# A change to a kernel

A Trainium2 kernel in raw Bass. Each change is traced through the code before it is run; then its result is given, and at the end why.

## The inputs

From the reference program:

~~~python
D_MODEL = 1024
BATCH = 1
SEQ = 512
DEPTH = 2
N_META = 16
EPS = 1e-6
A_HEADS = 4
A_WIDTH = D_MODEL
A_HEAD_DIM = A_WIDTH // A_HEADS
A_CHUNK = 64
B_WIDTH = D_MODEL
B_BLOCKS = 8
B_BLOCK_DIM = B_WIDTH // B_BLOCKS
B_CONV = 4
LRU_C = 8.0
C_HEADS = D_MODEL // 128
C_QK_DIM = D_MODEL // (2 * C_HEADS)
C_V_DIM = 2 * C_QK_DIM
ROT_DIM = C_QK_DIM // 4
ROPE_THETA = 500000.0
Q_BLOCK = 128
D_FF = 4 * D_MODEL
N_AB = (DEPTH + 1) // 2
N_C = DEPTH // 2
AB_SPLITS = [A_WIDTH, A_WIDTH, A_WIDTH, A_WIDTH, A_HEADS, A_HEADS, B_WIDTH, B_WIDTH]
AB_IN = sum(AB_SPLITS)
C_SPLITS = [C_HEADS * 2 * C_QK_DIM, C_HEADS * 2 * C_QK_DIM, C_HEADS * C_V_DIM]
C_IN = sum(C_SPLITS)
HEAD_DIM = 64
N_EVEN = (DEPTH + 1) // 2
N_ODD = DEPTH // 2
NORM_EPS = 1e-6
D_FF_2 = ((8 * D_MODEL // 3 + 255) // 256) * 256
POOL_WINDOWS = (2, 4, 8, 16)
POOL_GROUPS = len(POOL_WINDOWS)
POOL_WIDTH = D_MODEL // 4
POOL_GC = POOL_WIDTH // POOL_GROUPS
ATTN_Q_HEADS = (3 * D_MODEL // 4) // HEAD_DIM
def setup_inputs(seed=0):
    out = dict(first_inputs(seed))
    for name, value in second_inputs(seed + 1).items():
        if name != "x":
            out[name + "_2"] = value
    return out
def setup_inputs(seed=0):
    import zlib
    import numpy as np
    out = dict(_drawn_inputs(seed))
    spreads = {}
    factors = {'lru_b_r': 64.0,
     'lru_b_i': 52.262,
     'ev_sink_2': 8.0,
     'cv_dw_b_2': 6.577,
     'cv_ln_g_2': 4.577,
     'cv_ln_b_2': 26.56,
     'ssm_conv_b_2': 3.775,
     'ssm_D_2': 10.31,
     'ssm_norm_w_2': 5.222}
    for name, (base, spread) in spreads.items():
        noise = np.random.default_rng([zlib.crc32(name.encode()), seed]).standard_normal(out[name].shape)
        drawn = base * np.exp(spread * noise) if base else spread * noise
        out[name] = jnp.asarray(drawn.astype(out[name].dtype))
    for name, factor in factors.items():
        out[name] = (out[name] * factor).astype(out[name].dtype)
    return out
~~~

## The kernel

This version passes the check below. Parts that the changes do not touch are left out, as marked.

~~~python
import math
from contextlib import ExitStack
import numpy as np
import concourse.bass as bass
from concourse import mybir
P = 128
D = 1024
DT = D // P
META = 16
SEQ = 512
T1 = META + SEQ
T2 = SEQ
A_HEADS, A_DIM = 4, 256
# ... lines 14 to 16 left out
C_HEADS, C_QK, C_V = 8, 64, 128
# ... lines 18 to 29 left out
EPS = 1e-6
BIG = 1e30
CHUNKS = {}
def _plan():
# ... lines 34 to 36 left out
        CHUNKS[name] = n
# ... lines 38 to 46 left out
    for p, f in enumerate(FF1_PARTS):
        take(f"mlp1_up{p}", f)
        take(f"mlp1_down{p}", 8)
    def ffn(i):
        for p, f in enumerate(FF2_PARTS):
# ... lines 52 to 61 left out
    CHUNKS["end"] = n
_plan()
N_CHUNKS = CHUNKS["end"]
VEC = {}
def _vecs():
    n = 0
    for name, cols in (("norm_mix", 16), ("norm_mlp", 16), ("norm_final", 8), ("mlstm_norm", 8), ("conv_w", 32),
# ... lines 69 to 73 left out
        n += cols
    VEC["end"] = n
_vecs()
NORMS = {}
def _norms():
    q = base = 0
    order = [("ln", 4), ("ssm", 8)]
    for name, size in order:
        NORMS[name] = (q, base, size)
        q += 1
# ... lines 84 to 90 stand in the diff
    ctx = ExitStack()
    with ctx:
        def sb(name, shape, dt=f32):
            return ctx.enter_context(nc.sbuf_tensor(name, shape, dt))
# ... lines 95 to 100 left out
        YH, YL = sb("y_hi", [P, DT, T1], f32r), sb("y_lo", [P, DT, T1], f32r)
# ... lines 102 to 104 left out
        WH, WL = sb("w_hi", [P, 2, DT * P], f32r), sb("w_lo", [P, 2, DT * P], f32r)
        ident = sb("ident", [P, P])
# ... lines 107 to 111 left out
        V = sb("vecs_sb", [P, VEC["end"]])
        PW = sb("pool_w_sb", [P, 2, P])
        ROPE = sb("rope_sb", [P, 2, T1])
        SM = sb("small", [P, 64])
        ident_b, mask_b = sb("ident_bf16", [P, P], mybir.dt.bfloat16), sb("mask_bf16", [P, P], mybir.dt.bfloat16)
        C_SUM = sb("c_sums", [P, 34])
        COL = sb("columns", [P, 144])
        RS = sb("scale", [P, T1])
# ... lines 120 to 130 left out
        def area(at, tiles, width=T1):
            return AR[:, at * T1:at * T1 + tiles * width].rearrange("p (f t) -> p f t", t=width)
        G = ctx.enter_context(nc.psum_tensor("psum", [P, 8, 512], f32))
# ... lines 134 to 140 left out
        VCOL, SCOL, RCOL = (COL[:, 8 * i:8 * i + 8] for i in range(3))
# ... lines 142 to 148 left out
        tile_done, psum_free = sem("tile_done"), sem("psum_free")
# ... lines 150 to 157 left out
        h_ready, h_high, h_low = sem("h_ready"), sem("h_high"), sem("h_low")
        silu_done = sem("silu_done")
        ones_ready = sem("ones_ready")
        out_done = sem("out_done")
        st = {k: sem(k) for k in (
            "lru_w", "lru_sp", "lru_xc", "lru_ps", "lru_sg", "lru_ex", "lru_v", "lru_sq", "lru_h", "lru_ge",
# ... lines 164 to 170 stand in the diff
            "o_gp", "o_gq", "o_w", "o_m", "o_y", "o_yd", "o_z", "o_g", "o_gc", "o_mu", "o_xm", "o_sl")}
        block = ctx.enter_context(nc.Block())
        def is1(n):
            return n < CHUNKS["c_out"]
        def slots(n):
            return 2 if is1(n) else 4
        def acc(n, c):
            s = (n + c) % slots(n)
            return G[:, 2 * s:2 * s + 2, 0:T1 // 2] if is1(n) else G[:, s:s + 1, 0:T2]
# ... lines 180 to 235 left out
        def low_wait(eng, n, i=0, c=0):
            eng.wait_ge(low_ready, 4 * i + n + c + 1)
        def stream(sp):
            def loads(begin, end):
                first, last = -(-begin // 4), end // 4
                for n in range(begin, 4 * first):
                    low_wait(sp, n - 4)
                    load_chunk(sp, n, n % 4)
                with sp.Fori(0, last - first) as i:
                    for c in range(4):
                        low_wait(sp, 4 * first + c - 4, i, 0)
                        load_chunk(sp, 4 * i + 4 * first + c, c)
                for n in range(4 * last, end):
                    low_wait(sp, n - 4)
                    load_chunk(sp, n, n % 4)
            loads(4, N_CHUNKS)
        def split_high(act, n, i, c):
            act.wait_ge(raw_loaded[(n + c) % 4], 16 * (i + (n + c) // 4 + 1))
            at = n + 4 * i + c if isinstance(i, int) else None
            if at in FREE_AT:
                act.wait_ge(tile_done, FREE_AT[at])
            elif n + c >= 2:
                act.wait_ge(tile_done, 4 * i + n + c - 1)
            w = SPLIT_COLS.get(at, DT * P)
            nc.scalar.activation(weight_parts(n, i, c)[0][:, 0:w], RAW[:, (n + c) % 4, 0:w], ACT.Copy).then_inc(high_ready, 1)
        def pool_stream(pool, begin, end):
            def one(n, i, c):
                pool.wait_ge(high_ready, 4 * i + n + c + 1)
                if isinstance(i, int) and n + 4 * i + c in HELD:
                    pool.wait_ge(x_low, HELD[n + 4 * i + c])
                wh, wl = weight_parts(n, i, c)
                w = SPLIT_COLS.get(n + 4 * i + c, DT * P) if isinstance(i, int) else DT * P
                nc.gpsimd.tensor_tensor(wl[:, 0:w], RAW[:, (n + c) % 4, 0:w], wh[:, 0:w], ALU.subtract).then_inc(low_ready, 1)
            at = begin
            for a, b in ALONE:
                a, b = max(a, at), min(b, end)
                if a < b:
                    fours(pool, a - at, lambda i, c: one(at, i, c))
                    for n in range(a, b):
                        one(n, 0, 0)
                        pool_tap(pool, n - CHUNKS["xbc"] - 3)
                    at = b
            fours(pool, end - at, lambda i, c: one(at, i, c))
        def product(pe, n, count, hi, lo, kt=8, start=0, follow=False, parts=None):
            w = width(n)
            if start >= count:
                return
            if not start and not follow and parts is None:
                pe.wait_ge(psum_free, n + 4)
            def step(i, c, waits=False):
                low_wait(pe, n, i, c)
                pe.wait_ge(psum_free, 4 * i + n + c - slots(n) + 1 + 4)
                o = acc(n, c)
                banks = o.shape[1]
                wh, wl = weight_parts(n, i, c)
                last = None
                for k in range(kt):
                    if waits:
                        pe.wait_ge(h_low, parts + k + 1)
                    for p, (wt, x) in enumerate(((wh, hi), (wh, lo), (wl, hi))):
                        for a in range(banks):
                            last = mm(o[:, a, :], wt[:, k * P:k * P + P],
                                      x[:, k, a * (w // banks):(a + 1) * (w // banks)],
                                      start=(k == 0 and p == 0), stop=(k == kt - 1 and p == 2))
                last.then_inc(tile_done, 1)
            if parts is not None:
                step(0, 0, True)
                start = 1
            fours(pe, count, step, start=start)
# ... lines 305 to 309 left out
        def take(dve, n, count, op):
            dve.drain()
            def step(i, c):
                dve.wait_ge(tile_done, 4 * i + n + c + 1)
                op(acc(n, c), i, c).then_inc(psum_free, 1)
# ... lines 315 to 325 left out
        def take_scaled_add(dve, n, count, dst, w):
            def step(i, c):
                t = SCR[:, 4 + c % 2, 0:w]
                dve.drain()
                dve.wait_ge(tile_done, 4 * i + n + c + 1)
                tt(toks(t, n), acc(n, c), toks(RS[:, 0:w], n), ALU.mult).then_inc(psum_free, 1)
# ... lines 332 to 334 left out
        def split_act(act, name, his, w, start=0):
            for f, hi in enumerate(his, start):
                tmp = SCR[:, 2 + f % 2, 0:w]
                act.wait_ge(h_ready, READY_AT[name] + f + 1)
                nc.scalar.activation(hi, tmp, ACT.Copy).then_inc(h_high, 1)
        SPLIT_AT, READY_AT = {}, {}
# ... lines 341 to 347 left out
        at = ready = 0
# ... lines 349 to 354 left out
        def split_end(name):
            return sum(SPLIT_AT[name])
# ... lines 357 to 362 left out
        CLOSES = list(CLOSING)
# ... lines 364 to 385 left out
        def high_part(act, name, f, w):
            r = resid(not wide(name))[f]
            nc.scalar.activation(parts_of(name)[0][:, f, 0:w], r, ACT.Copy, scale=prep_gain(name, f)).then_inc(x_high, 1)
        def low_part(dve, name, f, w):
# ... lines 390 to 392 left out
            stt(lo[:, f, 0:w], r, prep_gain(name, f), hi[:, f, 0:w], ALU.mult, ALU.subtract).then_inc(x_low, 1)
# ... lines 394 to 408 left out
        def root_act(act, name, w):
            act.wait_ge(mean_ready, SUMS.index(name) + 1)
            n = len(token_tiles(w))
            nc.scalar.activation(SCOL[:, 0:n], VCOL[:, 0:n], ACT.Sqrt).then_inc(dev_ready, 1)
        def root_dve(dve, name, w, scale=1.0):
# ... lines 414 to 418 left out
            nc.vector.reciprocal(RCOL[:, 0:n], SCOL[:, 0:n]).then_inc(root_ready, 1)
# ... lines 420 to 451 left out
        def first_halves(pe, name, n):
            w, post = WIDE_SUMS.index(name), PRECEDING[name]
            low_wait(pe, n + 2)
# ... lines 455 to 470 left out
        def first_tiles(pe, name, n, more=None):
# ... lines 472 to 476 left out
            def passes(c, k):
                o = acc(n, c)
                parts = o.shape[1]
                for q, (wt, x) in enumerate(((WH, hi), (WH, lo), (WL, hi))):
                    for a in range(parts):
                        last = mm(o[:, a, :], wt[:, (n + c) % 2, k * P:k * P + P],
                                  x[:, k, a * (w // parts):(a + 1) * (w // parts)],
                                  start=(k == 0 and q == 0), stop=(k == DT - 1 and q == 2))
                if k == DT - 1:
                    last.then_inc(tile_done, 1)
# ... lines 487 to 546 left out
        BY_POOL = {name: [] if name == "final" else list(range(6)) if name in AFTER else list(range(8, 16))
                   for name in CLOSES}
        def count_of(name, m, by_pool):
            at = sum(len(BY_POOL[k]) if by_pool else 16 - len(BY_POOL[k]) for k in CLOSES[:CLOSES.index(name)])
# ... lines 551 to 635 left out
        def close_dve(dve, name, finish, y, g, scale):
# ... lines 637 to 681 left out
            def low(m):
                if name not in AFTER:
                    return
                nxt, f, c = AFTER[name], m % 8, half(m // 8)
                dve.wait_ge(x_high, PART_AT[nxt] + m + 1)
                stt(XL[:, f, c], r[f][:, c], prep_gain(nxt, f), XH[:, f, c], ALU.mult, ALU.subtract).then_inc(x_low, 1)
# ... lines 688 to 977 left out
        QA, KA, VF = area(0, 8), area(8, 8), area(26, 8)
# ... lines 979 to 991 left out
        LASTW = META
# ... lines 993 to 1001 left out
        def mlstm_pe(pe):
# ... lines 1003 to 1044 left out
            def scores(n):
# ... lines 1046 to 1049 left out
                for j in range(i + 1):
                    at = G[:, 7, 0:w] if j == 3 else G[:, n % 2, w * j:w * j + w]
# ... lines 1052 to 1117 left out
            pe.wait_ge(h_low, split_end("lru"))
# ... lines 1119 to 1125 left out
        def mlstm_act(act):
# ... lines 1127 to 1130 left out
            nc.scalar.activation(FE, FE, ACT.Exp, scale=-1.0).then_inc(st["ml_abs"], 1)
            def turned(f):
                bank = 2048 + 1024 * (f % 2)
                cols = slice(P * (f % 2), P * (f % 2) + P)
# ... lines 1135 to 1137 left out
                nc.scalar.activation(MVT_REST[0:META, f // 2, cols], GF[0:META, bank + 512:bank + 640],
                                     ACT.Copy).then_inc(st["ml_vc"], 1)
# ... lines 1140 to 1162 left out
            def scaled(n):
                i = ML_UNITS[n][1]
                act.wait_ge(st["ml_rc"], n + 1)
                if n >= 2:
                    act.wait_ge(st["ml_bk"], n - 1)
                last = nc.scalar.activation(HO[n % 2], G[:, 4 + n % 2, 0:A_DIM], ACT.Copy, scale=FLOOR[n % 2])
                if i == 3:
                    last = nc.scalar.activation(HO_END, G[0:LASTW, 7, 0:A_DIM], ACT.Copy, scale=FLOOR_END)
                last.then_inc(st["ml_o"], 1)
# ... lines 1172 to 1184 left out
            def head_root(h):
                act.wait_ge(hn_sum, h + 1)
                bank = 2048 + 1024 * (h % 2)
                nc.scalar.activation(HROOT[h], GF[:, bank:bank + T1], ACT.Sqrt, bias=EPS_COL,
                                     scale=1.0 / A_DIM).then_inc(hn_dev, 1)
# ... lines 1190 to 1198 left out
            for f in range(DT):
                split_high(act, CHUNKS["out_lru"] + 2, 0, f)
                act.wait_ge(h_ready, READY_AT["mh"] + f + 1)
                nc.scalar.activation(YH[:, f, :], SCR[:, 2 + f % 2, :], ACT.Copy).then_inc(h_high, 1)
# ... lines 1203 to 1205 left out
        def mlstm_dve(dve):
            n, rows = CHUNKS["gif"], slice(F_ROW, F_ROW + A_HEADS)
            dve.drain()
            dve.wait_ge(tile_done, n + 1)
            tt(toks(GX, 0), acc(n, 0)[rows, :, :], toks(RS[rows, :], 0), ALU.mult)
            tt(toks(GI, 0), acc(n, 0)[0:A_HEADS, :, :], toks(RS[0:A_HEADS, :], 0), ALU.mult).then_inc(psum_free, 1)
            dve.drain()
            ts(GX, GX, V[rows, VEC["f_bias"]:VEC["f_bias"] + 1], None, ALU.add).then_inc(st["ml_gx"], 1)
# ... lines 1214 to 1223 left out
            def value(f):
# ... lines 1225 to 1227 left out
                dve.wait_ge(tile_done, c + 1)
                tt(toks(MV[f % 2], 0), acc(c, 0), toks(RS[:, :], 0), ALU.mult).then_inc(psum_free, 1)
# ... lines 1230 to 1246 left out
            ts(RL, RL, -1.0, 88.0, ALU.mult, ALU.min).then_inc(st["ml_m"], 1)
# ... lines 1248 to 1264 left out
            def weighted(n):
# ... lines 1266 to 1273 left out
                if i == 3:
                    end = G[:, 7, 0:w + LASTW]
# ... lines 1276 to 1326 left out
            for f in range(DT):
                dve.wait_ge(tile_done, n + f + 1)
                tt(toks(MK[:, f, :], n), acc(n, f), toks(RS[:, :], n), ALU.mult).then_inc(psum_free, 1)
# ... lines 1330 to 1338 left out
            def normed(f):
                dve.drain()
                stt(SCR[:, 2 + f % 2, :], MQ[:, f, :], gains("mlstm_norm", 0)[f], HROOT[f // 2], ALU.mult,
                    ALU.mult).then_inc(h_ready, 1)
            def normed_low(f):
                dve.wait_ge(h_high, SPLIT_AT["mh"][0] + f + 1)
                tt(YL[:, f, :], SCR[:, 2 + f % 2, :], YH[:, f, :], ALU.subtract).then_inc(h_low, 1)
            n = CHUNKS["out_lru"]
            for f in range(DT):
                dve.wait_ge(tile_done, n + f + 1)
                tt(toks(H[:, f, :], n), acc(n, f), toks(H[:, f, :], n), ALU.add).then_inc(psum_free, 1)
# ... lines 1350 to 1360 left out
        PT_META = AR[:, 30 * T1 + 4 * T2:30 * T1 + 5 * T2]
        LAM, GAIN_C, RSUM, SHARE = (SM[:, a:a + 1] for a in (40, 41, 42, 43))
        NEGM = [SM[:, 44 + 2 * i:46 + 2 * i] for i in range(2)]
        SUM0, SUM1 = C_SUM[:, 0:32], [C_SUM[:, 32 + i:33 + i] for i in range(2)]
# ... lines 1365 to 1371 stand in the diff
            h, i = C_UNITS[n]
            first = 5 * h + i
            return [first] if i < 3 else [first, first + 1]
        def unit_of_pair(use):
            return QT * (use // 5) + min(use % 5, 3)
        def score_parts(n, c):
            h, i = C_UNITS[n]
# ... lines 1379 to 1388 left out
        def rope_dve(dve, f, dst, scale):
            n = CHUNKS["cq"] + f
            ps = acc(n, 0)
            dve.wait_ge(tile_done, n + 1)
            dve.drain()
            stt(toks(ROT_W[0], n), ps, scale, toks(ROPE[:, 0, :], n), ALU.mult, ALU.mult)
            for to, of in ((0, 32), (32, 0), (64, 96), (96, 64)):
                last = stt(toks(ROT_W[1][to:to + 32, :], n), ps[of:of + 32], scale, toks(ROPE[to:to + 32, 1, :], n),
# ... lines 1397 to 1400 left out
        def values_pe(pe, f):
# ... lines 1402 to 1404 left out
            for j in range(QT):
                nc.tensor.transpose(G[:, T_BANK, P * j:P * j + P], VF[:, f, META + P * j:META + P * j + P], ident[:, :])
            nc.tensor.transpose(G[:, O_BANK, 0:P], VF[:, f, 0:P], ident[:, :]).then_inc(st["c_vt"], 1)
        def values_act(act, f):
# ... lines 1409 to 1413 left out
            nc.scalar.activation(VT_META[0:META, P * f:P * f + P], G[0:META, O_BANK, 0:P],
                                 ACT.Copy).then_inc(st["c_vc"], 1)
        def diff_pe(pe):
            first_tiles(pe, "mix1", CHUNKS["cq"])
            product(pe, CHUNKS["cq"], 8, XH, XL, start=2, follow=True)
            product(pe, CHUNKS["ck"], 8, XH, XL, follow=True)
            for f in range(DT):
                product(pe, CHUNKS["cv"] + f, 1, XH, XL, follow=True)
# ... lines 1422 to 1428 left out
            def scores(n):
                h, i = C_UNITS[n]
                t0 = META + P * i
                held = score_pairs(n)[-1] - 3
                if held >= 0:
                    pe.wait_ge(st["c_e"], unit_of_pair(held) + 1)
                for a in range(len(score_parts(n, 0))):
                    for c in range(2):
                        bank, k0, k1 = score_parts(n, c)[a]
                        rows = slice(C_QK * c, C_QK * c + C_QK)
                        mm(G[:, bank, 0:k1 - k0], QA[rows, h, t0:t0 + P], KA[rows, h, k0:k1], start=True, stop=k1 <= t0)
                for c in range(2):
                    bank, k0, _ = score_parts(n, c)[-1]
                    last = mm(G[:, bank, t0 - k0:t0 - k0 + P], ident_b[:, :], mask_b[:, :], start=False, stop=True)
                last.then_inc(st["c_s"], 1)
            def values(n):
                h, i = C_UNITS[n]
                pe.wait_ge(st["c_ptc"], transposed(n))
                if i == 0 and h:
                    pe.wait_ge(st["c_o"], h)
                out = G[:, O_BANK, P * i:P * i + P]
                mm(out, PT_META[:, P * i:P * i + P], VT_META[:, P * h:P * h + P], start=True, stop=False)
                for b in range(i + 1):
# ... lines 1452 to 1457 stand in the diff
                if n + 2 < len(C_UNITS):
                    scores(n + 2)
                pe.wait_ge(st["c_pd"], n + 1)
                if n:
                    pe.wait_ge(st["c_ptc"], transposed(n - 1))
                e = E0[n % 2]
                for b in range(i + 1):
                    k0 = META + P * b
                    last = nc.tensor.transpose(G[:, T_BANK, P * b:P * b + P], e[:, k0:k0 + P], ident[:, :])
                if i < 3:
                    last = nc.tensor.transpose(G[:, T_BANK, 384:512], e[:, 0:P], ident[:, :])
                last.then_inc(st["c_pt"], 1)
                if n:
                    values(n - 1)
# ... lines 1472 to 1489 stand in the diff
            act_idle(act, CHUNKS["ck"], 8)
            for f in range(DT):
                act_idle(act, CHUNKS["cv"] + f, 1)
                if f:
# ... lines 1494 to 1497 left out
            def exponents(n):
# ... lines 1499 to 1501 left out
                w = META + P * (C_UNITS[n][1] + 1)
                for c, (e, total) in enumerate(((E0[n % 2], SUM0[:, n:n + 1]), (E1[n % 2], SUM1[n % 2]))):
# ... lines 1504 to 1506 left out
                last.then_inc(st["c_e"], 1)
            def squares(h):
                act.drain()
                act.wait_ge(st["c_o"], h + 1)
                for i in range(QT):
# ... lines 1512 to 1521 stand in the diff
                last = nc.scalar.activation(PT[:, 0:i + 1, P * i:P * i + P],
                                            G[:, T_BANK, 0:P * i + P].rearrange("p (j m) -> p j m", m=P), ACT.Copy)
                if i == 3:
                    last.then_inc(st["c_ptc"], 1)
                    act.wait_ge(st["c_pt"], transposed(n))
                if n == 0:
                    act.wait_ge(st["c_zero"], 2)
                nc.scalar.activation(PT_META[0:META, P * i:P * i + P], G[0:META, T_BANK, 384:512],
# ... lines 1530 to 1551 stand in the diff
                tt(ROPE[:, i, :], ROPE[:, i, :], RS[:, :], ALU.mult)
            for f in range(2):
                rope_dve(dve, f, QA[:, f, :], C_QK ** -0.5)
            nc.vector.memset(VT_META, 0.0).then_inc(st["c_zero"], 1)
# ... lines 1556 to 1560 left out
            nc.vector.tensor_copy(ident_b[:, :], ident[:, :])
            nc.vector.tensor_copy(mask_b[:, :], mask_le).then_inc(st["c_mask"], 1)
            for f in range(2, DT):
                rope_dve(dve, f, QA[:, f, :], C_QK ** -0.5)
# ... lines 1565 to 1569 left out
            tt(LAM, SM[:, 53:54], SM[:, 52:53], ALU.subtract)
            dve.drain()
            ts(LAM, LAM, -LAMBDA_INIT, None, ALU.add)
            ts(GAIN_C, vec("subln"), 1.0 - LAMBDA_INIT, None, ALU.mult)
            def maxima(n):
                dve.wait_ge(st["c_s"], n + 1)
                h, i = C_UNITS[n]
# ... lines 1577 to 1579 left out
                else:
                    for c in range(2):
                        last = nc.vector.reduce_max(NEGM[n % 2][:, c:c + 1], score_view(n, c), AX.XY, negate=True)
                last.then_inc(st["c_mx"], 1)
# ... lines 1584 to 1589 stand in the diff
            for n, (h, i) in enumerate(C_UNITS):
                if n + 1 < len(C_UNITS):
                    if n:
                        dve.wait_ge(st["c_e"], n)
# ... lines 1594 to 1597 left out
                dve.wait_ge(st["c_e"], n + 1)
                nc.vector.reciprocal(RSUM, SUM1[n % 2])
                dve.drain()
                stt(SHARE, RSUM, LAM, SUM0[:, n:n + 1], ALU.mult, ALU.mult)
# ... lines 1602 to 1629 stand in the diff
        EU, EQ, EK, EV, KD = area(0, 2), area(2, 6), area(8, 2), area(10, 2), area(12, 4)
        EVT = AR[:, 16 * T1:16 * T1 + 4 * 256].rearrange("p (j m) -> p j m", m=256)
        INV = YA[:, 4 * T1:4 * T1 + 2 * T2].rearrange("p (f t) -> p f t", t=T2)
        PP = area(22, 2)
# ... lines 1634 to 1657 left out
        def even_pe(pe):
# ... lines 1659 to 1710 left out
            def values(u):
# ... lines 1712 to 1714 left out
                if n == 0:
                    if p >= 2:
                        pe.wait_ge(h_low, SPLIT_AT["e_attn"][0] + p - 1)
# ... lines 1718 to 1764 left out
        def even_act(act):
# ... lines 1766 to 1768 left out
            for f in range(2):
                act_idle(act, CHUNKS["ev"] + f, 1)
                for i in range(2):
                    act.wait_ge(st["e_dup"], 2 * f + i + 1)
                    nc.scalar.activation(KD[:, 2 * f + i, 0:T2], G[:, 4 + i, :], ACT.Copy).then_inc(st["e_kd"], 1)
            for f in range(6):
                act_idle(act, CHUNKS["eq"] + f, 1)
                if f < 2:
                    act.wait_ge(st["e_vt"], f + 1)
                    nc.scalar.activation(EVT[:, :, P * f:P * f + P],
                                         G[:, 6 + f, :].rearrange("p (j m) -> p j m", m=P), ACT.Copy).then_inc(st["e_vc"], 1)
            def exponents(u):
# ... lines 1781 to 1785 left out
                for c in range(2):
                    at = 2 * u + c
# ... lines 1788 to 1790 left out
                if n == NB - 1:
                    for c in range(2):
                        cols = slice(8 * p + c, 8 * p + 8, 2)
                        last = nc.scalar.activation(E_SINK[:, cols], E_NEG[:, cols], ACT.Exp, bias=vec("sink", 2 * p + c))
                    last.then_inc(st["e_sk"], 1)
            def pair_high(p):
                act.wait_ge(st["e_ot"], p + 1)
                nc.scalar.activation(YH[:, 2 + p, 0:T2], G[:, 6 + p % 2, :], ACT.Copy).then_inc(h_high, 1)
            split_act(act, "e_pool", [YH[:, f, 0:T2] for f in range(2)], T2)
            exponents(0)
            for u, (p, n) in enumerate(E_UNITS):
# ... lines 1802 to 1804 left out
                if n in (0, 3):
                    act.wait_ge(st["e_pt"], u + 1)
                    nc.scalar.activation(EPT[u % 2][:, :, 0:w], G[:, 4:6, 0:w], ACT.Copy).then_inc(st["e_ptc"], 1)
# ... lines 1808 to 1811 left out
        def even_dve(dve):
# ... lines 1813 to 1822 left out
            def turned(n, cos, sin):
                dve.wait_ge(tile_done, n + 1)
                tt(cos, acc(n, 0)[:, 0, :], E_COS, ALU.mult)
                tt(sin, acc(n, 0)[:, 0, :], E_SIN, ALU.mult).then_inc(psum_free, 1)
# ... lines 1827 to 1869 left out
            def pair_out(p):
                cols = slice(8 * p, 8 * p + 8)
# ... lines 1872 to 1879 left out
                tt(EO[p % 2].rearrange("p (u m) -> p u m", m=HD), G[:, 6 + p % 2, :].rearrange("p (u m) -> p u m", m=HD),
                   E_REC[:, cols].rearrange("p (u a) -> p u a", a=1).broadcast_to([P, 8, HD]), ALU.mult).then_inc(st["e_o"], 1)
            def pair_low(p):
                dve.wait_ge(h_high, SPLIT_AT["e_attn"][0] + p + 1)
                tt(YL[:, 2 + p, 0:T2], G[:, 6 + p % 2, :], YH[:, 2 + p, 0:T2], ALU.subtract).then_inc(h_low, 1)
            dve.wait_ge(st["e_pm"], 1)
            for f in range(2):
                ts(SCR[:, 2 + f, 0:T2], G[:, 6 + f, :], vec("pool_scale", f), None, ALU.mult).then_inc(h_ready, 1)
# ... lines 1888 to 1890 left out
            for f in range(2):
                dve.wait_ge(h_high, SPLIT_AT["e_pool"][0] + f + 1)
                tt(YL[:, f, 0:T2], SCR[:, 2 + f, 0:T2], YH[:, f, 0:T2], ALU.subtract).then_inc(h_low, 1)
# ... lines 1894 to 1920 left out
        CS, OF, RK = columns(896, 3, 4, SSM_HEADS), columns(1088, 3, 2, SSM_HEADS), columns(1184, 3, NDH)
# ... lines 1922 to 1941 left out
        HG = SSM_HEADS // SSM_GROUPS
# ... lines 1943 to 1964 left out
        def odd_taps(step):
            at = 3 * min(step, 16) + 7 * max(step - 16, 0)
# ... lines 1967 to 2109 left out
        def odd_act(act):
# ... lines 2111 to 2124 left out
            for c in range(16):
# ... lines 2126 to 2142 left out
                nc.scalar.activation(conv_sum(c), STG[:, c % 2, 0:T2], ACT.Identity, bias=vec("sconv_b", c),
                                     scale=vec("sconv_w", c)).then_inc(st["o_ft"], 1)
# ... lines 2145 to 2147 left out
            def x_copy(f):
                act.wait_ge(st["o_xt"], f + 1)
                nc.scalar.activation(XST[:, :, P * f:P * f + P],
                                     G[:, 7 - 3 * (f % 2), :].rearrange("p (j m) -> p j m", m=P),
                                     ACT.Copy).then_inc(st["o_xc"], 1)
# ... lines 2153 to 2159 left out
            def score_copies(g):
                if g:
                    act.wait_ge(st["o_of"], 3 * g)
                for j in range(NB):
# ... lines 2164 to 2169 left out
                    nc.scalar.activation(CBD[g % 2][:, j, :], G[:, b, P * j:P * j + P], ACT.Copy).then_inc(st["o_cc"], 1)
# ... lines 2171 to 2190 left out
            nc.scalar.activation(SCR[:, 5, 0:T2], SCR[:, 4, 0:T2], ACT.Sqrt).then_inc(std_in, 1)
            for h in range(2, SSM_HEADS):
# ... lines 2193 to 2195 left out
                if h == 7:
# ... lines 2197 to 2200 left out
                    for f in range(4):
                        nc.scalar.activation(YH[:, f, 0:T2], CO[f], ACT.Copy).then_inc(h_high, 1)
# ... lines 2203 to 2207 left out
            nc.scalar.activation(SCR[:, 5, 0:T2], SCR[:, 4, 0:T2], ACT.Sqrt).then_inc(std_in, 1)
            for f in range(DT):
                split_high(act, n + f + 2, 0, 0)
                act.wait_ge(h_ready, READY_AT["ssm"] + f + 1)
                nc.scalar.activation(XH[:, f, 0:T2], SCR[:, 2 + f % 2, 0:T2], ACT.Copy).then_inc(h_high, 1)
            close_act(act, "oddp", [YO[:, f, 0:T2] for f in range(DT)])
        def odd_dve(dve):
# ... lines 2215 to 2217 left out
            dve.wait_ge(tile_done, CHUNKS["dt"] + 1)
            tt(DTR, acc(CHUNKS["dt"], 0)[0:32, 0, :], RS[0:32, 0:T2], ALU.mult).then_inc(psum_free, 1)
            dve.drain()
            dve.sem_inc(st["o_dt"], 1)
# ... lines 2222 to 2228 left out
            ts(tap_sum(1), GP[:, 1, 0:T2], vec("dw_w", 1), vec("dw_b", 1), ALU.mult, ALU.add).then_inc(st["o_gp"], 1)
# ... lines 2230 to 2236 left out
            def rates(c):
# ... lines 2238 to 2243 left out
                if c == 4:
# ... lines 2245 to 2251 left out
                    dve.sem_inc(st["o_dt"], 1)
                if c == 11:
# ... lines 2254 to 2273 left out
                    dve.sem_inc(st["o_dt"], 1)
# ... lines 2275 to 2304 left out
            for c in range(16):
# ... lines 2306 to 2308 left out
                dve.wait_ge(tile_done, CHUNKS["xbc"] + c + 1)
# ... lines 2310 to 2321 left out
            for c in range(8):
                dve.wait_ge(tile_done, CHUNKS["z"] + c + 1)
                tt(SZ[c], acc(CHUNKS["z"], c)[:, 0, :], RS[:, 0:T2], ALU.mult).then_inc(psum_free, 1)
                taps(16 + c)
            dve.drain()
            dve.sem_inc(st["o_gc"], 1)
            def scaled_rows(g):
                if g:
                    dve.wait_ge(st["o_of"], 3 * g)
                for k in range(3):
                    cols = CS[:, k, :, HG * g:HG * g + HG].rearrange("p j (h a) -> p j h a", a=1)
                    tt(XS[:, k, :, :].rearrange("p j (h m) -> p j h m", m=HP),
                       XST[:, :, 256 * g:256 * g + 256].rearrange("p j (h m) -> p j h m", m=HP),
                       cols.broadcast_to([P, NB, HG, HP]), ALU.mult).then_inc(st["o_xs"], 1)
            def from_carried(g):
                for k in range(3):
                    use = 7 * g + 4 + k
                    dve.wait_ge(st["o_of"], 3 * g + k + 1)
                    cols = OF[:, k, :, HG * g:HG * g + HG].rearrange("p a (h b) -> p a h b", b=1)
                    tt(YOFF[k].rearrange("p (a h m) -> p a h m", a=2, m=HP),
                       G[:, 4 + use % 2, :].rearrange("p (a h m) -> p a h m", a=2, m=HP),
                       cols.broadcast_to([P, 2, HG, HP]), ALU.mult).then_inc(st["o_oe"], 1)
# ... lines 2344 to 2360 left out
            ts(SCR[:, 4, 0:T2], G[:, 7, :], 1.0 / 512, EPS, ALU.mult, ALU.add).then_inc(var_in, 1)
            for h in range(SSM_HEADS):
# ... lines 2363 to 2378 left out
                if h == 10:
                    for f in range(4):
                        dve.wait_ge(h_high, SPLIT_AT["o_g"][0] + f + 1)
                        tt(YL[:, f, 0:T2], CO[f], YH[:, f, 0:T2], ALU.subtract).then_inc(h_low, 1)
# ... lines 2383 to 2393 left out
            ts(SCR[:, 4, 0:T2], G[:, 4, :], 1.0 / D, EPS, ALU.mult, ALU.add).then_inc(var_in, 1)
# ... lines 2395 to 2398 left out
            def normed(f):
                stt(SCR[:, 2 + f % 2, 0:T2], XBC[:, f, 0:T2], vec("ssm_norm", f), SCR[:, 4, 0:T2], ALU.mult,
# ... lines 2401 to 2403 left out
            for f in range(DT):
# ... lines 2405 to 2407 left out
                dve.wait_ge(h_high, SPLIT_AT["ssm"][0] + f + 1)
                tt(XL[:, f, 0:T2], SCR[:, 2 + f % 2, 0:T2], XH[:, f, 0:T2], ALU.subtract).then_inc(h_low, 1)
# ... lines 2410 to 2416 left out
        def _(sp):
# ... lines 2418 to 2422 left out
            for dst, src in ((ident[:, :], mats[:, 0, :]), (LRU_W, lru_w), (MATS[:, :, :], mats[:, 1:8, :]),
# ... lines 2424 to 2429 left out
                sp.dma_start(out[P * f:P * f + P, c:c + HALF], H[:, f, META + c:META + c + HALF]).then_inc(out_done, 16)
            sp.wait_ge(out_done, 16 * 2 * DT)
        @block.gpsimd
        def _(pool):
# ... lines 2434 to 2439 stand in the diff
        @block.scalar
        def _(act):
            act.wait_ge(vecs_loaded, 16)
            for f in range(DT):
# ... lines 2444 to 2463 left out
        def _(dve):
# ... lines 2465 to 2487 left out
        def _(pe):
# ... lines 2489 to 2500 left out
def _chunks(w, k0, kt, columns):
    m = len(columns) * P if isinstance(columns, list) else columns.stop - columns.start
    if isinstance(columns, list):
        cols = np.concatenate([np.arange(c, c + P) for c in columns])
# ... lines 2505 to 2512 left out
def pack_weights(x):
# ... lines 2514 to 2527 left out
    for l in range(2):
        at = 0
# ... lines 2530 to 2540 left out
    for i in range(4):
        g, u, d = (x[f"ffn_w_{s}_2"][i // 2, i % 2] for s in ("gate", "up", "down"))
        at = 0
# ... lines 2544 to 2638 left out
~~~

## The check

Each version is built for the chip and then run in the instruction-level simulator with its race detector on. The run must end, and the outputs must be finite and agree with the reference within bounds. A version can fail by a data race, a semaphore race, a deadlock, NaN or inf, wrong values, a read of memory that it has not written, or a refusal by the build. The simulator fills memory that was never written with NaN and refuses most reads of bytes that still belong to an earlier tile.

## Change 1, to the kernel above

~~~diff
--- before.py
+++ after.py
@@ -84,7 +84,7 @@
         base += size
 _norms()
 def build(nc, xT, weights, vecs, mats, lru_w, pool_w, rope1, rope2, pool_inv, out):
-    f32, f32r = mybir.dt.float32, mybir.dt.float32r
+    f32, f32r, I32 = mybir.dt.float32, mybir.dt.float32r, mybir.dt.int32
     ALU, ACT, AX = mybir.AluOpType, mybir.ActivationFunctionType, mybir.AxisListType
     tt, stt, ts = nc.vector.tensor_tensor, nc.vector.scalar_tensor_tensor, nc.vector.tensor_scalar
     mm = nc.tensor.matmul
@@ -164,7 +164,7 @@
             "ml_gate", "ml_abs", "ml_m", "ml_em", "ml_np", "ml_tr", "ml_col", "ml_vt", "ml_vc", "ml_bc", "ml_bk",
             "ml_s", "ml_o", "ml_d", "ml_p", "ml_pv", "ml_h", "ml_gx", "ml_rc", "ml_og",
             "c_lam", "c_lex", "c_zero", "c_mask", "c_rope", "c_vt", "c_vc", "c_s", "c_mx", "c_e", "c_pd", "c_pt",
-            "c_ptc", "c_pv", "c_o", "c_ss", "c_dev", "c_sq", "c_root", "c_onl", "c_onh", "c_ot",
+            "c_ptc", "c_pv", "c_o", "c_ss", "c_dev", "c_sq", "c_root", "c_on", "c_onl", "c_onh", "c_ot",
             "e_pool", "e_pm", "e_dup", "e_kd", "e_rot", "e_rope", "e_vt", "e_vc", "e_mask", "e_s", "e_mx", "e_e", "e_sk",
             "e_pt", "e_ptc", "e_ptd", "e_pv", "e_o", "e_ot", "inv_loaded",
             "o_dt", "o_ab", "o_tr", "o_ft", "o_xe", "o_cv", "o_si", "o_xt", "o_xc", "o_cb", "o_cc", "o_xs", "o_of", "o_oe", "o_fs", "o_bc",
@@ -1365,7 +1365,9 @@
         QT = T2 // P
         C_UNITS = [(h, i) for h in range(C_HEADS) for i in range(QT)]
         T_BANK, O_BANK = 6, 7
-        C_SS, C_DEV, C_ROOT = (COL[:, 32 * i:32 * i + 32] for i in range(3))
+        C_SS, C_DEV, C_ROOT, C_STEP = (COL[:, 32 * i:32 * i + 32] for i in range(4))
+        def turned_bank(h):
+            return T_BANK if h == C_HEADS - 1 else [b for b in range(6) if (b - CHUNKS["c_out"]) % 4 > 1 or b > 3][h % 4]
         def transposed(n):
             return n + 1 + (n + 1) // QT
         def score_pairs(n):
@@ -1452,6 +1454,19 @@
                     last = mm(out, PT[:, b, P * i:P * i + P], VT[:, b, P * h:P * h + P], start=False, stop=(b == i))
                 if i == QT - 1:
                     last.then_inc(st["c_pv"], 1)
+            def turned_out(h):
+                if h < C_HEADS - 1:
+                    pe.wait_ge(st["c_on"], h + 1)
+                    pe.wait_ge(st["c_e"], len(C_UNITS))
+                    if h >= 4:
+                        pe.wait_ge(h_low, SPLIT_AT["ch"][0] + h - 3)
+                else:
+                    pe.wait_ge(st["c_onl"], 1)
+                    pe.wait_ge(st["c_onh"], 1)
+                    pe.wait_ge(st["c_ptc"], transposed(len(C_UNITS) - 1))
+                for i in range(QT):
+                    last = nc.tensor.transpose(G[:, turned_bank(h), P * i:P * i + P], QA[:, h, P * i:P * i + P], ident[:, :])
+                last.then_inc(st["c_ot"], 1)
             scores(0)
             scores(1)
             for n, (h, i) in enumerate(C_UNITS):
@@ -1472,18 +1487,29 @@
                 if i == 3:
                     pe.wait_ge(st["c_ptc"], transposed(n) - 1)
                     nc.tensor.transpose(G[:, T_BANK, 384:512], e[:, 0:P], ident[:, :]).then_inc(st["c_pt"], 1)
+                if h == C_HEADS - 1 and i >= 2:
+                    for g in range(3 * i - 6, 3 * i - 3):
+                        turned_out(g)
             values(len(C_UNITS) - 1)
-            for h in range(C_HEADS):
-                pe.wait_ge(st["c_onl"], h + 1)
-                pe.wait_ge(st["c_onh"], h + 1)
-                if h >= 4:
-                    pe.wait_ge(h_low, SPLIT_AT["ch"][0] + h - 3)
-                for i in range(QT):
-                    last = nc.tensor.transpose(G[:, h % 4, P * i:P * i + P], QA[:, h, P * i:P * i + P], ident[:, :])
-                last.then_inc(st["c_ot"], 1)
-            pe.wait_ge(psum_free, CHUNKS["c_out"] + 4)
-            pe.wait_ge(h_low, split_end("ch"))
-            product(pe, CHUNKS["c_out"], 8, YH, YL, follow=True)
+            turned_out(C_HEADS - 2)
+            n = CHUNKS["c_out"]
+            def passes(c, k):
+                for q, (wt, x) in enumerate(((WH, YH), (WH, YL), (WL, YH))):
+                    last = mm(acc(n, c)[:, 0, :], wt[:, (n + c) % 2, k * P:k * P + P], x[:, k, 0:T2],
+                              start=(k == 0 and q == 0), stop=(k == DT - 1 and q == 2))
+                if k == DT - 1:
+                    last.then_inc(tile_done, 1)
+            pe.wait_ge(psum_free, n + 4)
+            pe.wait_ge(st["c_e"], len(C_UNITS))
+            low_wait(pe, n)
+            low_wait(pe, n + 1)
+            for k in range(DT):
+                if k == DT - 2:
+                    turned_out(C_HEADS - 1)
+                pe.wait_ge(h_low, SPLIT_AT["ch"][0] + k + 1)
+                for c in range(2):
+                    passes(c, k)
+            product(pe, n, 8, YH, YL, start=2, follow=True)
         def diff_act(act):
             first_act(act, "mix1", CHUNKS["cq"])
             act_idle(act, CHUNKS["cq"], 8, start=1)
@@ -1512,10 +1538,16 @@
                     last = nc.scalar.activation(RS[:, P * i:P * i + P], QA[:, h, P * i:P * i + P], ACT.Square,
                                                 accum_out=C_SS[:, QT * h + i:QT * h + i + 1])
                 last.then_inc(st["c_ss"], 1)
+            def high(h):
+                act.wait_ge(st["c_ot"], h + 1)
+                nc.scalar.activation(YH[:, h, 0:T2], G[:, turned_bank(h), :], ACT.Copy, scale=GAIN_C).then_inc(h_high, 1)
             exponents(0)
             for n, (h, i) in enumerate(C_UNITS):
                 if n + 1 < len(C_UNITS):
                     exponents(n + 1)
+                if n == len(C_UNITS) - 1:
+                    high(0)
+                    high(1)
                 if h and i < 3:
                     act.wait_ge(st["c_pv"], h)
                 act.wait_ge(st["c_pt"], transposed(n) - (i == 3))
@@ -1530,22 +1562,37 @@
                                      ACT.Copy).then_inc(st["c_ptc"], 1)
                 if i == 2 and h:
                     squares(h - 1)
+            for h in range(2, 5):
+                high(h)
             squares(C_HEADS - 1)
-            act.wait_ge(st["c_dev"], 1)
-            nc.scalar.activation(C_DEV, C_DEV, ACT.Sqrt).then_inc(st["c_sq"], 1)
-            act.wait_ge(st["c_root"], 1)
-            def scaled(h):
-                for i in range(2):
-                    last = nc.scalar.activation(QA[:, h, P * i:P * i + P], QA[:, h, P * i:P * i + P], ACT.Copy,
-                                                scale=C_ROOT[:, QT * h + i:QT * h + i + 1])
-                last.then_inc(st["c_onl"], 1)
-            scaled(0)
-            for h in range(C_HEADS):
-                if h + 1 < C_HEADS:
-                    scaled(h + 1)
-                act.wait_ge(st["c_ot"], h + 1)
-                nc.scalar.activation(YH[:, h, 0:T2], G[:, h % 4, :], ACT.Copy, scale=GAIN_C).then_inc(h_high, 1)
+            high(5)
+            high(6)
+            act.wait_ge(st["c_root"], C_HEADS)
+            for i in range(2):
+                h = C_HEADS - 1
+                last = nc.scalar.activation(QA[:, h, P * i:P * i + P], QA[:, h, P * i:P * i + P], ACT.Copy,
+                                            scale=C_ROOT[:, QT * h + i:QT * h + i + 1])
+            last.then_inc(st["c_onl"], 1)
+            high(C_HEADS - 1)
             tail_act(act, CHUNKS["c_out"], "mlp1", resid(True), T2, True)
+        def diff_pool(pool):
+            for h in range(C_HEADS - 1):
+                cols = slice(QT * h, QT * h + QT)
+                x, y, t = C_DEV[:, cols], C_ROOT[:, cols], C_STEP[:, cols]
+                pool.wait_ge(st["c_dev"], h + 1)
+                for _ in range(3):
+                    nc.gpsimd.tensor_tensor(t, y, y, ALU.mult)
+                    pool.drain()
+                    nc.gpsimd.tensor_tensor(t, t, x, ALU.mult)
+                    pool.drain()
+                    nc.gpsimd.tensor_scalar(t, t, -0.5, 1.5, ALU.mult, ALU.add)
+                    pool.drain()
+                    last = nc.gpsimd.tensor_tensor(y, y, t, ALU.mult)
+                    pool.drain()
+                last.then_inc(st["c_root"], 1)
+                o = QA[:, h, 0:T2].rearrange("p (j m) -> p j m", m=P)
+                nc.gpsimd.tensor_tensor(o, o, y.rearrange("p (j m) -> p j m", m=1).broadcast_to([P, QT, P]),
+                                        ALU.mult).then_inc(st["c_on"], 1)
         def diff_dve(dve):
             first_dve(dve, "mix1", CHUNKS["cq"])
             for i in range(2):
@@ -1584,6 +1631,30 @@
             def head_out(h):
                 dve.wait_ge(st["c_pv"], h + 1)
                 nc.vector.tensor_copy(QA[:, h, 0:T2], G[:, O_BANK, :]).then_inc(st["c_o"], 1)
+            def deviation(h):
+                cols = slice(QT * h, QT * h + QT)
+                stt(C_DEV[:, cols], SUM0[:, cols], EPS, SUM0[:, cols], ALU.mult, ALU.mult)
+                dve.drain()
+                dve.wait_ge(st["c_ss"], h + 1)
+                stt(C_DEV[:, cols], C_SS[:, cols], 1.0 / C_V, C_DEV[:, cols], ALU.mult, ALU.add)
+                dve.drain()
+                ts(C_ROOT[:, cols].bitcast(I32), C_DEV[:, cols].bitcast(I32), -0.5, 1597463007.0, ALU.mult,
+                   ALU.add).then_inc(st["c_dev"], 1)
+            def rooted(h):
+                cols = slice(QT * h, QT * h + QT)
+                x, y, t = C_DEV[:, cols], C_ROOT[:, cols], C_STEP[:, cols]
+                dve.drain()
+                for _ in range(3):
+                    tt(t, y, y, ALU.mult)
+                    dve.drain()
+                    stt(t, t, -0.5, x, ALU.mult, ALU.mult)
+                    dve.drain()
+                    last = stt(y, t, 1.5, y, ALU.add, ALU.mult)
+                    dve.drain()
+                last.then_inc(st["c_root"], 1)
+            def low(h):
+                dve.wait_ge(h_high, SPLIT_AT["ch"][0] + h + 1)
+                stt(YL[:, h, 0:T2], G[:, turned_bank(h), :], GAIN_C, YH[:, h, 0:T2], ALU.mult, ALU.subtract).then_inc(h_low, 1)
             maxima(0)
             dve.wait_ge(st["c_vt"], DT)
             nc.vector.memset(PT_META, 0.0).then_inc(st["c_zero"], 1)
@@ -1602,28 +1673,22 @@
                 dve.drain()
                 stt(E0[n % 2][:, 0:w], E1[n % 2][:, 0:w], SHARE, E0[n % 2][:, 0:w], ALU.mult,
                     ALU.add).then_inc(st["c_pd"], 1)
+                if i == 3 and h:
+                    deviation(h - 1)
+            for h in range(3):
+                low(h)
             head_out(C_HEADS - 1)
-            dve.drain()
-            tt(SUM0, SUM0, SUM0, ALU.mult)
-            dve.drain()
-            ts(SUM0, SUM0, EPS, None, ALU.mult)
-            dve.drain()
-            dve.wait_ge(st["c_ss"], C_HEADS)
-            stt(C_DEV, C_SS, 1.0 / C_V, SUM0, ALU.mult, ALU.add).then_inc(st["c_dev"], 1)
-            dve.wait_ge(st["c_sq"], 1)
-            nc.vector.reciprocal(C_ROOT, C_DEV)
-            dve.drain()
-            dve.sem_inc(st["c_root"], 1)
-            def scaled(h):
-                o = QA[:, h, 2 * P:4 * P].rearrange("p (j m) -> p j m", m=P)
-                r = C_ROOT[:, QT * h + 2:QT * h + 4].rearrange("p (j m) -> p j m", m=1)
-                tt(o, o, r.broadcast_to([P, 2, P]), ALU.mult).then_inc(st["c_onh"], 1)
-            scaled(0)
-            for h in range(C_HEADS):
-                if h + 1 < C_HEADS:
-                    scaled(h + 1)
-                dve.wait_ge(h_high, SPLIT_AT["ch"][0] + h + 1)
-                stt(YL[:, h, 0:T2], G[:, h % 4, :], GAIN_C, YH[:, h, 0:T2], ALU.mult, ALU.subtract).then_inc(h_low, 1)
+            low(3)
+            low(4)
+            deviation(C_HEADS - 1)
+            rooted(C_HEADS - 1)
+            h = C_HEADS - 1
+            o = QA[:, h, 2 * P:4 * P].rearrange("p (j m) -> p j m", m=P)
+            r = C_ROOT[:, QT * h + 2:QT * h + 4].rearrange("p (j m) -> p j m", m=1)
+            tt(o, o, r.broadcast_to([P, 2, P]), ALU.mult).then_inc(st["c_onh"], 1)
+            low(5)
+            low(6)
+            low(7)
             dve.drain()
             r = resid(True)
             tail_dve(dve, CHUNKS["c_out"], "mlp1", T2, lambda ps, f: tt(r[f], ps[:, 0, :], r[f], ALU.add), True)
@@ -2434,6 +2499,10 @@
             at = 0
             for name in CLOSES[1:]:
                 end = min(CHUNKS[CLOSING[name][0]] + 11, N_CHUNKS)
+                if at <= CHUNKS["c_out"] < end:
+                    pool_stream(pool, at, CHUNKS["c_out"] + 2)
+                    diff_pool(pool)
+                    at = CHUNKS["c_out"] + 2
                 pool_stream(pool, at, end)
                 close_pool(pool, name)
                 at = end
~~~

### Trace

1. Hunks in order.
- `I32` alias.
- New semaphore `c_on`.
- `C_STEP` = `COL[:, 96:128]` and `turned_bank(h)`.
- PE: `turned_out(h)`, called for heads 0-2 at unit 30, 3-5 at unit 31, 6 after the last `values`, and 7 inside the `c_out` product. That product now opens with two interleaved tiles.
- ACT: `high(h)` spread around the end of the unit loop. The batch Sqrt and its `c_sq` go.
- Pool: `diff_pool`, which does Newton steps on `C_ROOT` and scales `QA`.
- DVE: `deviation`, `rooted`, `low`. The batch root goes.
- Pool block: the stream is cut at `CHUNKS["c_out"] + 2` and `diff_pool` is put there.

2. Bounds. `COL` is `[P, 144]` and `C_STEP` ends at 128, so it fits. `VCOL`, `SCOL` and `RCOL` lie in columns 0:24, under `C_SS` as before. Every `C_STEP` read follows a write of the same columns (`t = y*y` first). No printed line shows another live user of 96:128.

3. Banks. `acc(c_out, c)` has `slots` 4, so c = 0, 1 use banks c_out%4 and the next one mod 4. The list in `turned_bank` keeps the two of banks 0-3 with `(b - CHUNKS["c_out"]) % 4 > 1`, plus 4 and 5, which makes four entries. Heads 0-3 take them in order, heads 4-6 reuse entries 0-2, and head 7 takes bank 6. Do transposes land on scores still being read? `turned_out` waits `c_e` at 32. Each exponent unit follows its maxima, so ACT and DVE reads are finished. Reuse by head 4 waits `h_low` at SPLIT+1, that is `low(0)`, which itself followed `high(0)`. Heads 5 and 6 wait for `low(1)` and `low(2)` likewise. Bank 6 for head 7 waits `c_ptc` at transposed(31) = 32 + 8 = 40, the last copy out of it.

4. Could the interleaved tiles hurt each other's accumulation? They sit in different banks, and the Trainium skill says a first matmul clears only its own bank. Transposes of head 7 go to bank 6. The first two tiles from `start=2` use the other two banks, where heads 0, 1, 4 and 5 were turned. All `low` reads are over, because k = 7 waited h_low SPLIT+8. Weight slots are `(n + c) % 2`. `split_high` for c_out+2 waits tile_done at c_out+1, and the c = 0 tile raises that after its last read.

5. Deadlock, PE unit 30. Its `c_pt` increments come before `turned_out(0..2)`. The wait for `c_e` 32 needs `exponents(31)`, which ACT runs at the top of its trip 30, ahead of its `c_pt` wait. Its maxima run in DVE trip 30, and `scores(31)` was issued in PE trip 29. `c_on` 3 needs only `deviation(0..2)`, executed in DVE trips 7, 11 and 15. `deviation(0)` in trip 7 waits `c_ss` 1 from ACT trip 6. That trip needs `c_pt` of unit 6, which follows DVE trip 6. The `head_out` call within the loop is left out.

6. PE unit 31. ACT trip 31 runs `high(0)` and `high(1)`, needing `c_ot` 2, already raised in PE trip 30. Then it copies PT. PE then runs `turned_out(3)`, and `turned_out(4)` waits for `low(0)`. DVE reaches `low(0)` after `deviation(6)`, which waits `c_ss` 7 from ACT trip 30. `turned_out(5)` waits for `low(1)`. `low(2)` needs `high(2)`, which needs `c_ot` 3. No cycle. `values(31)` raises `c_pv` 8, `head_out(7)` raises `c_o` 8, and `turned_out(6)` waits `low(2)` and `c_on` 7.

7. Tail. DVE runs `low(3)`, `low(4)`, `deviation(7)`, where `c_ss` 8 comes from `squares(7)` after `high(4)`, and `high(4)` needs `c_ot` 5, already given. Then `rooted(7)`, the upper half scaling with `c_onh`, and `low(5)`. ACT runs `high(5)`, `high(6)`, waits `c_root` 8, and raises `c_onl`. PE waits h_low SPLIT+1 to SPLIT+6 for k = 0..5, then turns head 7 at k = 6 with both halves ready. `high(7)` and `low(7)` follow, then k = 7. The chain ends.

8. `c_root` has two incrementing engines: Pool seven times, DVE once. Can the wait for 8 be met by the wrong set? There are eight increments in all, so 8 needs every one. Moreover `high(6)` waited `c_ot` 7, hence `c_on` 7, hence Pool's last Newton step. The order of Pool's seventh against DVE's one is open, but the wait takes all of them. ACT reads columns 28 and 29, which DVE wrote.

9. Pool data. `C_DEV` and the seed are written by DVE, with `c_dev` on the seed `ts` and a drain between dependent writes. Pool waits `h + 1`, and later heads touch other columns. Drains separate Pool's steps, and each core reads only its own partitions. `QA[:, h]` was read by `squares(h)` before `c_ss`, and PE waits `c_on`. No PSUM operand appears on Pool. `last.then_inc` is called after a drain was emitted. It attaches to the earlier instruction object, and that write is the one announced.

10. The seed. `ts` on int32 views computes in fp32: bits * -0.5 + 1597463007. The skill says integers are exact only below 2^24, so the seed is off by up to some 64-128 units, a relative shift near 1e-5. Three Newton steps from a 3.5% seed error give about 2e-3, then 5e-6, then fp32 level. Pool's form t = 1.5 - 0.5*x*y² and DVE's (t + 1.5)*y agree. `C_DEV` is C_SS/128 + EPS*SUM0², the old value, and positive.

11. Does Pool reach `diff_pool` before it is needed? It first finishes chunks up to c_out+1. `split_high` of c_out+1 waits tile_done at c_out, all earlier tiles. By the visible two-ahead pattern of `act_idle` these splits precede attention, but its body is left out. The intervals from `at` to `end` are contiguous, so the condition fires once. The cut moves the base of `fours`. `RAW` slot `(n + c) % 4` and the waits follow any base. `HELD` and `SPLIT_COLS` act only for integer `i`, and which chunks those tables hold is left out. Nothing printed puts one in a changed group.

12. `YH` is now written from ACT trip 31 on. `QA`, `KA`, `VF` and `PT_META` lie in `AR`, while `YH` is its own tensor. `GAIN_C` was written by DVE before the units. `low` takes one PSUM input. Removed waits `c_sq` and the old per-head `c_onl`/`c_onh` leave no waiter behind.

13. Weighing. No fault is found on the printed lines. The riskiest new access is `turned_out` writing former score banks while attention still runs, closed by `pe.wait_ge(st["c_e"], len(C_UNITS))`. Residual doubts are the shared `c_root`, the int32 seed on DVE and the regrouped Pool stream. The forecast is a pass.

Verdict before the run: it passes the check (chance of passing: 77 in 100).

### Result

The version passed the check. It also gave the right result on a Trainium2 chip.

## Why change 1 passed

A near version failed with a data race:

~~~text
PsumBankConflict: PSUM bank conflict (core 0): PE WRITE(psum) and the earlier DVE READ(psum) both use PSUM bank 2, partitions 0-31, and nothing orders them: the earlier instruction is DVE instruction #843 and engine PE is only synchronized with DVE instructions through #840.
[cut]
~~~

From that version to this one:

~~~diff
--- before.py
+++ after.py
@@ -1368,5 +1368,5 @@
         C_SS, C_DEV, C_ROOT, C_STEP = (COL[:, 32 * i:32 * i + 32] for i in range(4))
         def turned_bank(h):
-            return T_BANK if h == C_HEADS - 1 else 2 + h % 4
+            return T_BANK if h == C_HEADS - 1 else [b for b in range(6) if (b - CHUNKS["c_out"]) % 4 > 1 or b > 3][h % 4]
         def transposed(n):
             return n + 1 + (n + 1) // QT
~~~

The easiest break is the early start of `c_out`. Its first two tiles write their PSUM banks at k = 0, after `pe.wait_ge(h_low, SPLIT_AT["ch"][0] + k + 1)`, while DVE still has later `low(h)` reads of turned heads to run.

The last earlier `h_low` wait on PE is in `turned_out(6)`, at SPLIT+3, which is `low(2)`. Nothing therefore orders `low(3)` to `low(6)` before the k = 0 matmuls, so those heads must not lie in the tiles' banks.

`acc` gives the tiles banks `c_out` and `c_out + 1` modulo 4. The condition `(b - CHUNKS["c_out"]) % 4 > 1 or b > 3` in `turned_bank` leaves exactly those two out.

The near version used `2 + h % 4`, which puts heads 0 and 4 in bank 2. Its message says PE's write to bank 2 is synchronized with DVE only through #840, while #843 reads that bank. Likely #840 is `low(2)` and #843 is `low(4)`, with `head_out` and `low(3)` between, and the write is a first-pass `c_out` matmul.

The deciding rule is in the message and on the PSUM skill page: a TensorE write and a VectorE read of one bank and quadrant need an order. The two tiles' remaining passes, and the tiles from `start=2`, are safe by bank or by the later `h_low` waits.

The trace in hindsight. The forecast was right. Step 3 decided it by deriving the banks `turned_bank` keeps, but it and step 4 never posed the real question: the k = 0 matmuls against the unfinished `low(3)` to `low(6)` reads. Step 13 named another access as riskiest, `turned_out` over score banks.

Step 5 is false in "`c_on` 3 needs only `deviation(0..2)`": Pool must also finish `pool_stream(pool, at, CHUNKS["c_out"] + 2)` and its Newton steps for those heads.

Step 11 rested on the left-out `act_idle` and the contents of `HELD` and `SPLIT_COLS`; step 5 set aside the left-out `head_out` call. The passing run settles, for these inputs, the doubts on the shared `c_root`, the int32 seed and the regrouped stream.

To carry over. When a product is started before its last operands are ready, list the PSUM banks its first tiles write and check that every still-pending read by another engine is in a different bank or is waited for before the first matmul that writes its bank.
